# A change to a kernel

A Trainium2 kernel in Tile. Each change is traced through the code before it is run; then its result is given, and at the end why.

## The inputs

From the reference program:

~~~python
D_MODEL = 1024
BATCH = 1
SEQ = 256
DEPTH = 2
GRID_W = 64
CTX_LEN = 256
N_MIXERS = 2
CHUNK = 64
EPS = 1e-6
N_ADA = 6
M_HEADS = 4
M_DV = D_MODEL // M_HEADS
M_DK = M_DV // 2
M_CONV = 3
M_QK = M_HEADS * M_DK
M_V = M_HEADS * M_DV
M_PROJ = 2 * M_QK + 2 * M_V + 4 * M_HEADS
H_HEADS = 8
H_DK = 128
H_DV = D_MODEL // H_HEADS
H_K = H_HEADS * H_DK
H_V = H_HEADS * H_DV
H_PROJ = 3 * H_K + 2 * H_V
N_EXPERTS = 16
N_GROUPS = 4
E_PER_GROUP = N_EXPERTS // N_GROUPS
TOP_K = 2
D_EXPERT = 512
N_MLSTM = (DEPTH + 1) // 2
N_HGRN = DEPTH // 2
kernel_name = 'hybrid_mlstm_hgrn2_moe_dit'
_drawn_inputs = setup_inputs
def setup_inputs(seed: int = 0) -> dict:
    key = jax.random.key(seed)
    ks = iter(jax.random.split(key, 32))
    f32 = jnp.float32
    def w(shape, fan_in, scale=1.0):
        return (scale * fan_in ** -0.5) * jax.random.normal(next(ks), shape, f32)
    def gain(shape):
        return 1.0 + 0.05 * jax.random.normal(next(ks), shape, f32)
    def small(shape, s=0.02):
        return s * jax.random.normal(next(ks), shape, f32)
    forget_base = jnp.linspace(3.0, 6.0, M_HEADS, dtype=f32)
    zeros_h = jnp.zeros((M_HEADS,), f32)
    gate_base = jnp.concatenate([zeros_h, forget_base, zeros_h, forget_base])
    return {
        'x': jax.random.normal(next(ks), (BATCH, SEQ, D_MODEL), f32),
        'c': jax.random.normal(next(ks), (BATCH, D_MODEL), f32),
        'ctx': jax.random.normal(next(ks), (BATCH, CTX_LEN, D_MODEL), f32),
        'c_ctx': jax.random.normal(next(ks), (D_MODEL,), f32),
        'ada_w': w((DEPTH, D_MODEL, N_ADA * D_MODEL), D_MODEL, 0.5),
        'ada_b': small((DEPTH, N_ADA * D_MODEL)),
        'norm_mix_g': gain((DEPTH, D_MODEL)),
        'norm_ffn_g': gain((DEPTH, D_MODEL)),
        'final_g': gain((D_MODEL,)),
        'm_w_in': w((N_MLSTM, D_MODEL, M_PROJ), D_MODEL),
        'm_conv_w': w((N_MLSTM, M_CONV, 2 * M_QK), M_CONV),
        'm_conv_b': small((N_MLSTM, 2 * M_QK)),
        'm_gate_b': gate_base + small((N_MLSTM, 4 * M_HEADS), 0.1),
        'm_head_g': gain((N_MLSTM, M_V)),
        'm_w_out': w((N_MLSTM, M_V, D_MODEL), M_V),
        'h_w_in': w((N_HGRN, D_MODEL, H_PROJ), D_MODEL),
        'h_lower_bounds': small((DEPTH, 2 * H_K), 0.1),
        'h_head_g': gain((N_HGRN, H_V)),
        'h_w_out': w((N_HGRN, H_V, D_MODEL), H_V),
        'router_w': w((D_MODEL, N_EXPERTS), D_MODEL),
        'router_bias': small((N_EXPERTS,), 0.01),
        'e_w_gate': w((DEPTH, N_EXPERTS, D_MODEL, D_EXPERT), D_MODEL),
        'e_w_up': w((DEPTH, N_EXPERTS, D_MODEL, D_EXPERT), D_MODEL),
        'e_w_down': w((DEPTH, N_EXPERTS, D_EXPERT, D_MODEL), D_EXPERT),
    }
def setup_inputs(seed=0):
    import zlib
    import numpy as np
    out = dict(_drawn_inputs(seed))
    spreads = {}
    factors = {'m_conv_b': 8.0, 'm_head_g': 3.044, 'h_lower_bounds': 8.0, 'h_head_g': 2.81}
    for name, (base, spread) in spreads.items():
        noise = np.random.default_rng([zlib.crc32(name.encode()), seed]).standard_normal(out[name].shape)
        drawn = base * np.exp(spread * noise) if base else spread * noise
        out[name] = __import__('jax').numpy.asarray(drawn.astype(out[name].dtype))
    for name, factor in factors.items():
        out[name] = (out[name] * factor).astype(out[name].dtype)
    return out
~~~

## The kernel

This version passes the check below. Parts that the changes do not touch are left out, as marked.

~~~python
import math
from contextlib import ExitStack
import concourse.bass as bass
import concourse.tile as tile
from concourse import mybir
from concourse.masks import make_identity
import concourse._compat as _compat
def _warn_once_fixed(msg, *args, **kwargs):
    kwargs.pop("level", None)
_compat.warn_once_per_call_stack = _warn_once_fixed
_compat.log.warn_once_per_call_stack = _warn_once_fixed
FT = mybir.dt.float32
FR = mybir.dt.float32r
I32 = mybir.dt.int32
U32 = mybir.dt.uint32
AF = mybir.ActivationFunctionType
OP = mybir.AluOpType
# ... lines 18 to 22 left out
KT = 8
NE = 16
# ... lines 25 to 29 left out
class Net:
    def __init__(self, tc, st):
# ... lines 32 to 36 left out
        self.wk = st.enter_context(tc.tile_pool(name="wk", bufs=2))
# ... lines 38 to 40 left out
        self.plan, self.loaded, self.free = [], 0, 0
        self.queue, self.limit, self.later = [], None, []
        self.units, self.ready, self.la = [], [], 1
    def constants(self):
# ... lines 45 to 50 left out
        nc.gpsimd.affine_select(out=self.upper, in_=self.ones, pattern=[[1, 128]], compare_op=OP.is_gt,
                                fill=0.0, base=0, channel_multiplier=-1)
    def psum(self, tag, shape=(128, 512)):
        return self.ps.tile(list(shape), FT, name=tag, tag=tag, bufs={"mm": 4, "s": 2, "bc": 2}[tag])
    def add(self, key, src, shape, pool="p"):
        self.plan.append((key, src, shape, pool))
    def pump(self):
        while self.loaded < (len(self.plan) if self.limit is None else self.limit):
            key, src, shape, pool = self.plan[self.loaded]
# ... lines 60 to 62 left out
            if sum(1 for e in self.plan[self.free:self.loaded] if e[3] == pool) >= cap:
                return
            t = (self.wp if pool == "p" else self.wx).tile([128, 4096], FT, name="w", tag="w")
            v = t[:, 0:shape[0] * shape[1]].rearrange("p (k n) -> p k n", k=shape[0])
# ... lines 67 to 102 left out
    def split(self, w, pool=False):
# ... lines 104 to 107 left out
        sh = lambda t: t.rearrange("p (a b) -> p a b", b=w.shape[-1])
        nc.scalar.activation(sh(hi), w, AF.Copy)
# ... lines 110 to 114 left out
    def warm(self, n):
        p = self.psum("mm")
        for _ in range(n):
            self.nc.tensor.matmul(p, self.ident, self.ones[:, None, :].to_broadcast([128, 4, 128]), start=True, stop=True)
# ... lines 119 to 124 left out
    def vector_loads(self, c, c_ctx, norm_mix_g, norm_ffn_g, conv_w, conv_b, m_head_g, h_head_g, lower):
# ... lines 126 to 131 left out
        for a, src in (("c", c_ctx[None, :]), (1, c), ("nm", norm_mix_g), ("nf", norm_ffn_g), ("cw", conv_w),
# ... lines 133 to 138 left out
            eng.dma_start(R[o:o + src.shape[0]], src)
    def vectors(self, i):
# ... lines 141 to 145 left out
        if i == 0:
            nc.scalar.activation(self.cT[:, :, 0:2], p[:, :, 0:2], AF.Silu)
# ... lines 148 to 157 left out
    def ada_chunk(self, l, g, a, ada_w):
        self.add(("ada", l, g, a), [(slice(0, 2048), ada_w[l].rearrange("(a k p) n -> a p k n", k=2, p=128)[a][
            :, :, g * 2048:(g + 1) * 2048])], (2, 2048))
    def ada0_chunk(self, a, ada_w):
        self.add(("ada0", a), [(slice(v * 256, v * 256 + 256), ada_w[0].rearrange("(k p) n -> p k n", p=128)[
# ... lines 163 to 170 left out
    def ada0(self, norm):
        nc, ab = self.nc, self.ab0
        G = self.G1[0] = self.const.tile([128, 2, KT], FT, name="G01")
        for a in range(4):
# ... lines 175 to 181 left out
            m = self.wk.tile([128, 512], FT, name="mr", tag="t3")[:, 0:128]
# ... lines 183 to 186 left out
            x = slice(2 * a, 2 * a + 2)
            nc.vector.tensor_copy(self.modc[0][:, 0:2, :, x],
                                  p.rearrange("p (v t r) -> p v r t", v=2, t=2)[:, :, 0:2])
            nc.vector.scalar_tensor_tensor(G[:, :, x], self.modc[0][:, 1, :, x], 1.0,
                                           self.cols[:, None, x, norm].to_broadcast([128, 2, 2]),
# ... lines 192 to 201 left out
    def ada(self, l, g, ahead=None):
        nc = self.nc
        ab = self.bias.pop(0)
        if g == 2:
            ng = self.wk.tile([128, 512], FT, name="ng", tag="t3")[0:64]
# ... lines 207 to 212 left out
        m = self.wk.tile([128, 512], FT, name="mr", tag="t3")
# ... lines 214 to 234 left out
    def scaled(self, l, vec, g):
        o = self.const.tile([128, 2, KT], FT, name=f"G{l}{vec}")
        self.nc.vector.scalar_tensor_tensor(o, self.modc[l][:, vec], 1.0,
                                            self.cols[:, None, :, g].to_broadcast([128, 2, KT]),
# ... lines 239 to 252 left out
        return self.wk.tile([128, 256], mybir.dt.bfloat16, name="junk", tag="junk", bufs=1)[:, 0:n]
# ... lines 254 to 265 left out
    def normT(self, l, S, cols=False, dg=None):
# ... lines 267 to 301 left out
        def second(i, k2, f):
            sl = slice(i * 256, i * 256 + 256)
            nc.scalar.activation(hi[:, k2:k2 + 2, sl], f, AF.Copy)
# ... lines 305 to 318 left out
    def tok_proj(self, xT, js, ps):
        js = list(js)
        ps += [self.psum("mm") for _ in range((len(js) + 1) // 2)]
        for kk in range(0, KT, 4):
            u = self.unit()
            for i, j in enumerate(js):
                for k in range(4):
                    self.mm3(ps[i // 2][:, (i % 2) * 256:(i % 2) * 256 + 256],
                             [x[:, kk + k, j * 128:(j + 1) * 128] for x in xT], [x[:, k] for x in u],
# ... lines 328 to 341 left out
    def gate_bias(self, p):
# ... lines 343 to 345 left out
        nc.tensor.matmul(p, self.gb, self.ones[0:1, None, :].to_broadcast([1, 4, 128]), start=False, stop=False)
# ... lines 347 to 357 left out
    def m_chunk(self, w_in, h):
        src = w_in.rearrange("(k p) n -> p k n", p=128)
        self.add(("m", h), [(slice(d, d + n), src[:, :, o:o + n]) for d, o, n in
                            ((0, h * 128, 128), (128, 512 + h * 128, 128), (256, 1024 + h * 256, 256))], (KT, 512))
    def col_chunk(self, key, w, o):
        self.add(key, [(slice(0, 512), w.rearrange("(k p) n -> p k n", p=128)[:, :, o:o + 512])], (KT, 512))
    def gates(self, p):
# ... lines 365 to 369 left out
        nc.scalar.activation(z, p, AF.Copy)
# ... lines 371 to 377 left out
        def scan(out, x, f, b, op):
            for o, q, r, sl, init in ((0, f, f, slice(0, 512), 0.0), (32, b, b, slice(255, None, -1), 0.0),
                                      (32, b, b, slice(511, 255, -1), out[32:36, 0:1])):
# ... lines 381 to 396 left out
    def m_conv(self, h, a, p):
# ... lines 398 to 400 left out
        xs = self.wk.tile([128, 2, 256], FT, name="cx", tag="t2")
        nc.scalar.activation(xs.rearrange("p a b -> p (a b)"), p, AF.Copy)
# ... lines 403 to 408 left out
    def m_proj(self, h, hT, out, ys=None):
# ... lines 410 to 424 left out
        for i, p in enumerate(ps):
            nc.scalar.activation(V[:, 2 * i:2 * i + 2, 0:256], p.rearrange("p (j n) -> p j n", j=2), AF.Copy)
        for y in ys:
            nc.scalar.activation(y, y, AF.Silu)
# ... lines 429 to 440 left out
    def m_core(self, h, q, k, V, H):
        nc, mp = self.nc, self.mp
        nm, Wt, pos = [], [], ({}, {})
        for d in range(2):
            b = self.psum("bc", [128, 512])
            nc.tensor.matmul(b, self.ident[0:36, 32 * d + h:32 * d + h + 1].to_broadcast([36, 128]), self.nM,
                             start=True, stop=True)
            m = mp.tile([128, 4, 128], FT, name="nmask", bufs=2)
            nc.vector.tensor_tensor(m, b.rearrange("p (a b) -> p a b", a=4),
                                    self.neg[:, d][:, None, :].to_broadcast([128, 4, 128]), op=OP.add)
            nm.append((b, m))
            Wt.append(mp.tile([128, 10, 128], FT, name=f"W{d}", tag=f"W{d}"))
        for s in range(4):
# ... lines 454 to 457 left out
            for d in range(2):
                W = Wt[d]
# ... lines 460 to 463 left out
                for r0, r1 in self.runs([t for t in ts if t != s]):
                    nc.scalar.activation(W[:, at[r0]:at[r0] + r1 - r0],
                                         nm[d][0][:, r0 * 128:r1 * 128].rearrange("p (a b) -> p a b", b=128),
                                         AF.Exp, bias=a)
                nc.scalar.activation(W[:, at[s]], nm[d][1][:, s], AF.Exp, bias=a)
                for r0, r1 in self.runs(ts):
                    x = W[:, at[r0]:at[r0] + r1 - r0]
                    nc.vector.tensor_tensor(x, x, S[:, r0 * 128:r1 * 128].rearrange("p (a b) -> p a b", b=128),
                                            op=OP.mult)
        for t in range(4):
            if t % 2 == 0:
                yield
            for d in range(2):
# ... lines 477 to 486 left out
                if d == 0:
                    nc.scalar.activation(o, p[:, 0:256], AF.Copy, scale=r)
                else:
                    nc.vector.scalar_tensor_tensor(o, p[:, 0:256], r, o, op0=OP.mult, op1=OP.add)
    def gate(self, H, hT, js, func, heads, u):
# ... lines 492 to 498 left out
        for a, p in enumerate(ps):
            g = self.wk.tile([128, 512], FT, name="og", tag="t2")
# ... lines 501 to 507 left out
    def readout(self, H, nj, gcol, out, cols=False):
# ... lines 509 to 512 left out
        for k in range(KT):
# ... lines 514 to 523 left out
            nc.scalar.activation(a, p, AF.Copy, scale=g)
            nc.vector.scalar_tensor_tensor(b, p, g, a.bitcast(FT), op0=OP.mult, op1=OP.subtract)
    def out_proj(self, H, gcol, cols, S, g, l, side):
# ... lines 527 to 534 left out
        for u in range(4):
            x = slice(u * 256, (u + 1) * 256)
# ... lines 537 to 544 left out
            for j in range(nj):
                t = self.wk.tile([128, 512], FT, name="upd", tag="t3")[:, 0:256]
# ... lines 547 to 553 left out
    def router_T(self, S, ST, u):
        nc = self.nc
        nj = len(S)
        for k in (2 * u, 2 * u + 1):
# ... lines 558 to 560 left out
            nc.scalar.activation(ST[:, k], p[:, :nj * 128], AF.Copy)
# ... lines 562 to 566 left out
    def hgrn_consts(self):
# ... lines 568 to 587 left out
        sx, tx = [self.wk.tile([128, 512], I32, name=n, tag="t2")[:, 0:128] for n in ("sx", "tx")]
# ... lines 589 to 596 left out
        self.one255 = self.ones[:, 0:1].to_broadcast([128, 255])
    def h_chunk(self, w_in, h):
        src = w_in.rearrange("(k p) n -> p k n", p=128)
        self.add(("h", h), [(slice(a * 128, (a + 1) * 128), src[:, :, a * D + h * 128:a * D + (h + 1) * 128])
                            for a in range(3)], (KT, 384))
    def h_proj(self, h, hT, out):
# ... lines 603 to 605 left out
        T = hq.tile([128, 3, 256], FT, name="T", bufs=2)
# ... lines 607 to 609 left out
        for a in range(3):
# ... lines 611 to 617 left out
            if a == 0:
                nc.scalar.activation(q, p[:, 256:], AF.Silu)
# ... lines 620 to 623 left out
            s = self.wk.tile([128, 512], FT, name="sgm", tag="t2")
            nc.scalar.activation(s, p, AF.Sigmoid, scale=-1.0)
            f = self.wk.tile([128, 512], FT, name="fc", tag="t3")
            nc.scalar.activation(f[:, 0:256], s[:, 0:256], AF.Identity, scale=l1, bias=1.0)
            nc.scalar.activation(T[:, d], s[:, 256:], AF.Identity, scale=l1, bias=1.0)
            nc.scalar.activation(X[:, d, 0:256], s[:, 256:], AF.Copy, scale=om)
# ... lines 630 to 641 left out
    def h_core(self, h, pr, I, O):
# ... lines 643 to 645 left out
        hs = slice(h * 128, (h + 1) * 128)
# ... lines 647 to 649 left out
        def prep(a):
            hh = 1 << a
            nb = 256 // hh
            T = tl[-1]
            kq = kqs[a] = hq.tile([128, 512], FT, name="kq", bufs=4)
            nc.scalar.activation(view(kq, 0, [[2 * hh, nb], [hh, 2], [1, hh]]),
                                 view(X, 0, [[2 * hh, nb], [512 + hh, 2], [1, hh]]), AF.Copy)
# ... lines 657 to 663 left out
        def score(k_, q_):
            p = self.psum("s", [128, 2, 128])
            for j in range(2):
                t = slice(j * 128, (j + 1) * 128)
# ... lines 668 to 681 left out
        nc.scalar.activation(kt.rearrange("p a b -> p (a b)"), p, AF.Copy)
# ... lines 683 to 690 left out
        nc.scalar.activation(St.rearrange("p a b -> p (a b)"), p[:, 0:256], AF.Copy)
# ... lines 692 to 694 left out
        v.tensor_tensor(Ad, p, self.ident[:, None, :].to_broadcast([128, 2, 128]), op=OP.mult)
# ... lines 696 to 708 left out
        T = tl[-1]
# ... lines 710 to 712 left out
        nc.scalar.activation(qs[:, 0, 0:128], X[:, 1, 256:384], AF.Copy)
        nc.scalar.activation(qs[:, 1, 128:], X[:, 0, 384:512], AF.Copy)
# ... lines 715 to 719 left out
        nc.scalar.activation(view(A, 128, [[128, 2], [1, 128]]), p, AF.Copy)
# ... lines 721 to 723 left out
        for j in range(2):
            p = self.psum("bc", [128, 2, 128])[:, 0]
            t = slice(j * 128, (j + 1) * 128)
# ... lines 727 to 730 left out
            nc.scalar.activation(O[:, j, hs], p, AF.Copy)
    def moe_consts(self, router_w, router_bias):
# ... lines 733 to 738 left out
        it = self.wk.tile([128, 512], I32, name="it", tag="t2")
# ... lines 740 to 747 left out
        nc.vector.tensor_scalar(self.e512, ei[0:1, None, :].to_broadcast([1, 4, NE]), 512.0, None, op0=OP.mult)
# ... lines 749 to 752 left out
        self.blk = c.tile([1, 8, NE], FT, name="blk")
        nc.vector.tensor_copy(self.blk, bi.rearrange("p (b e) -> p b e", e=NE))
# ... lines 755 to 761 left out
    def router_consts(self, l):
# ... lines 763 to 767 left out
        for i in range(2):
            nc.vector.tensor_tensor(rwG[:, i], self.rw, G[:, i][:, :, None].to_broadcast([128, KT, 32]), op=OP.mult)
            for k in range(KT):
                nc.tensor.matmul(p[:, i], self.modc[l][:, 3, i, k:k + 1].to_broadcast([128, 128]), self.rw[:, k],
                                 start=k == 0, stop=k == KT - 1)
        nc.vector.tensor_copy(cst, p[:, :, 0:NE])
    def route(self, l, S, side, rows):
        nc, wk, mo, v = self.nc, self.h2p, self.mo, self.nc.vector
        J = len(S)
        T = self.T = J * 128
        pi = wk.tile([128, 2, J], I32, name="pi", bufs=1)
# ... lines 779 to 782 left out
        nc.scalar.activation(lg[:32 * J], self.lgT[:32 * J], AF.Copy)
# ... lines 784 to 794 left out
        def modulated(j):
            h = self.h2p.tile([128, D], FT, name=f"h2{j}")
            if j < 2:
                nc.scalar.activation(h, S[j], AF.Copy, scale=r[:, j:j + 1])
# ... lines 799 to 805 left out
        bc = lambda a: a[:, None, :].to_broadcast([128, J, NE])
# ... lines 807 to 816 left out
        v.tensor_tensor(f2(m2), hi[:, :, 0], hi[:, :, 1], op=OP.min)
        v.tensor_tensor(f2(m3), lo[:, :, 0], lo[:, :, 1], op=OP.max)
        v.tensor_tensor(m2, m2, m3, op=OP.max)
        v.tensor_tensor(gs, m1, m2, op=OP.add)
        def first_max(x, n, oh, rank):
            m = wk.tile([128, J], FT, name="fm", bufs=2)
            e = wk.tile([128, J, n], FT, name=f"fe{n}", bufs=2)
            mb = lambda: m[:, :, None].to_broadcast([128, J, n])
            v.tensor_reduce(m, x, axis=AX.X, op=OP.max)
            v.tensor_tensor(e, x, mb(), op=OP.is_ge)
            v.tensor_tensor(e, e, rank[:, None, :].to_broadcast([128, J, n]), op=OP.mult)
            v.tensor_reduce(m, e, axis=AX.X, op=OP.max)
            v.tensor_tensor(oh, e, mb(), op=OP.is_ge)
        goh, pen = m1, m2
        first_max(gs, 4, goh, self.erank[:, 0:4])
        v.tensor_scalar(pen, goh, -1.0, 1e30, op0=OP.add, op1=OP.mult)
        gb = lambda a: a[:, :, :, None].to_broadcast([128, J, 4, 4])
        s4 = sel.rearrange("p j (g e) -> p j g e", g=4)
        v.tensor_tensor(s4, s4, gb(goh), op=OP.mult)
        v.tensor_tensor(s4, s4, gb(pen), op=OP.add)
        oh = wk.tile([128, 2, J, NE], FT, name="oh", bufs=1)
        first_max(sel, NE, oh[:, 0], self.erank)
        v.scalar_tensor_tensor(sel, oh[:, 0], -4e30, sel, op0=OP.mult, op1=OP.add)
        first_max(sel, NE, oh[:, 1], self.erank)
        M = wk.tile([128, J, NE], FT, name="M", bufs=1)
        v.tensor_tensor(M, oh[:, 0], oh[:, 1], op=OP.add)
        p = self.psum("s", [128, 128])
        pp = p[:, :J * NE]
        nc.tensor.matmul(pp, self.upper, M.rearrange("p j e -> p (j e)"), start=True, stop=False)
        for j in range(J - 1):
            nc.tensor.matmul(p[:, (j + 1) * NE:J * NE].rearrange("p (j e) -> p j e", e=NE), self.ones,
                             M[:, j][:, None, :].to_broadcast([128, J - 1 - j, NE]), start=False, stop=False)
        nc.tensor.matmul(pp, self.ones[0:1], self.e512[:, :J].rearrange("p j e -> p (j e)"), start=False, stop=True)
        for j in range(J):
            nc.tensor.matmul(p[:, 64:64 + NE], self.ones, M[:, j], start=j == 0, stop=j == J - 1)
        x = wk.tile([128, 2, J, NE], FT, name="rx", bufs=2)
        w = wk.tile([128, 2, J], FT, name="rw", bufs=1)
        d = wk.tile([128, J], FT, name="rd", bufs=1)
        v.tensor_tensor(x, oh, s[:, None].to_broadcast([128, 2, J, NE]), op=OP.mult)
        v.tensor_reduce(w, x, axis=AX.X, op=OP.add)
        v.tensor_tensor(d, w[:, 0], w[:, 1], op=OP.add)
        v.reciprocal(d, d)
        v.tensor_tensor(w, w, d[:, None, :].to_broadcast([128, 2, J]), op=OP.mult)
        for j in range(2, J):
            modulated(j)
        x = wk.tile([128, 2, J, NE], FT, name="rx", bufs=2)
        v.tensor_tensor(x, oh, pp.rearrange("p (j e) -> p j e", e=NE)[:, None].to_broadcast([128, 2, J, NE]), op=OP.mult)
        qi = wk.tile([128, 2, J], I32, name="qi", bufs=1)
        qs = wk.tile([128, 2, J], I32, name="qs", bufs=1)
        with nc.allow_low_precision(reason="whole numbers below 2^13"):
            v.tensor_reduce(qi, x, axis=AX.X, op=OP.add)
        v.tensor_scalar(qs, qi, 63, None, op0=OP.bitwise_and)
        sf = wk.tile([128, 2, J], FT, name="qsf", bufs=1)
        cf = wk.tile([128, 2, J], FT, name="qcf", bufs=1)
        v.tensor_copy(sf, qs)
        v.scalar_tensor_tensor(cf, qs, -1.0, qi, op0=OP.mult, op1=OP.add)
        hp = self.h2p
        A = hp.tile([128, 2, J, 128], FT, name="A")
        kj = [(k, j) for k in range(2) for j in range(J)]
        p2 = self.psum("s", [128, 3, 128])
        for k, j in kj:
            v.tensor_scalar(A[:, k, j], self.iotaS, sf[:, k, j:j + 1], None, op0=OP.is_equal)
            B = hp.tile([128, 128], FT, name="B", bufs=4)
            v.tensor_scalar(B, self.iotaC, cf[:, k, j:j + 1], pb[:, k, j:j + 1], op0=OP.is_equal, op1=OP.mult)
            nc.tensor.matmul(p2[:, 0], A[:, k, j], B, start=(k, j) == kj[0], stop=(k, j) == kj[-1])
        ix = mo.tile([128, 2, NE * 8], I32, name="slotix", bufs=1)
        f0 = hp.tile([128, 128], FT, name="f0")
        f1 = hp.tile([128, 128], FT, name="f1")
        v.tensor_scalar(f0, p2[:, 0], float(T - 4096), -2.0 * T, op0=OP.is_ge, op1=OP.mult)
        v.tensor_scalar(f1, p2[:, 0], 2.0, self.half8, op0=OP.mult, op1=OP.add)
        v.tensor_tensor(ix[:, 0], f0, f1, op=OP.add)
        v.tensor_copy(ix[:, 1], f1)
        self.ix = ix.bitcast(U32)
        NB = T // 64
        fl = wk.tile([1, NB, NE], FT, name="flf", bufs=1)
        self.fl = mo.tile([1, NB, NE], I32, name="fl", bufs=1)
        self.lv = mo.tile([1, NE], I32, name="lv", bufs=1)
        self.anym = mo.tile([1, 1], I32, name="anym", bufs=1)
        v.tensor_tensor(fl, p[0:1, None, 64:64 + NE].to_broadcast([1, NB, NE]), self.blk[:, :NB], op=OP.is_gt)
        v.tensor_tensor(self.lv, fl[:, 1], fl[:, 2], op=OP.add)
# ... lines 897 to 902 stand in the diff
        v.tensor_scalar(self.tk, ix[:, 0], self.half, None, op0=OP.subtract)
        self.sw = mo.tile([128, 2, 128], FT, name="sw", bufs=1)
        def weights(i):
            sj = [(k, j) for k, j in kj if side[j] == i]
            for k, j in sj:
                B = hp.tile([128, 128], FT, name="B", bufs=4)
                v.tensor_scalar(B, self.iotaC, cf[:, k, j:j + 1], w[:, k, j:j + 1], op0=OP.is_equal, op1=OP.mult)
                nc.tensor.matmul(p2[:, 1 + i], A[:, k, j], B, start=(k, j) == sj[0], stop=(k, j) == sj[-1])
            nc.scalar.activation(self.sw[:, i], p2[:, 1 + i], AF.Copy)
        self.scat = []
        for e in range(self.AHEAD):
            self.gather(e, 0)
        for e in range(self.MORE):
            self.moves(self.gather, e)
        if 0 in side:
            weights(0)
        self.x0 = self.xpose(self.xtile(0, 0), 0)
        weights(1)
    NP, AHEAD, MORE = 3, 3, 2
    def moe_tiles(self):
# ... lines 923 to 929 stand in the diff
    def ytile(self, e, b):
        return self.yt[b][e % len(self.yt[b])]
    def gather(self, e, b, x=None):
        nc = self.nc
        a = e * 8 + b
        nc.gpsimd.indirect_dma_start(
            out=self.xtile(e, b) if x is None else x, out_offset=None,
            in_=self.H2.rearrange("t (h c) -> (t h) c", h=2),
            in_offset=bass.IndirectOffsetOnAxis(ap=self.ix[:, 0, a:a + 1], axis=0),
            bounds_check=2 * self.T - 1, oob_is_err=False)
    def scatter(self, e, b):
        c = e * 8 + b
        self.nc.gpsimd.memset(self.spacer, 0.0)
        i = self.nc.gpsimd.indirect_dma_start(
            out=self.F[self.l].rearrange("t (h c) -> (t h) c", h=2),
            out_offset=bass.IndirectOffsetOnAxis(ap=self.ix[:, 1, c:c + 1], axis=0),
            in_=self.ytile(e, b), in_offset=None,
            bounds_check=4 * self.T - 1, oob_is_err=False)
        for x in self.scat:
            self.tc.declare_no_dep(i.ins, x.ins, reason="rows of other tokens or choices")
        self.scat.append(i)
    def xpose(self, x, b):
        nc = self.nc
        p = self.psum("s" if b else "bc")
        for q in range(4):
            nc.tensor.transpose(p[:, q * 128:(q + 1) * 128], x[:, q * 128:(q + 1) * 128], self.ident)
# ... lines 956 to 996 stand in the diff
        return self.tc.Switch({eng[x][0]: eng[x][1].value_load(f, min_val=0, max_val=n - 1) for x in engines}, n)
    def moves(self, move, e, engines="g"):
        for arm in self.arms(self.lv[:, e:e + 1], 3, engines):
            for b in range(1, 1 + arm):
                move(e, b)
    def choice(self, e, b):
        c = e * 8 + b
        P = self.xtile(e + 1, b)[:, 0:self.T] if b < self.NP else self.xg[1][2][:, 0:self.T]
        self.nc.vector.tensor_scalar(P, self.it2, self.tk[:, c:c + 1], None, op0=OP.is_equal)
        return P
    def combine(self, e, b, y=None, P=None, after=None):
        nc = self.nc
        y = self.ytile(e, b) if y is None else y
        P = self.choice(e, b) if P is None else P
        for j, s in enumerate(self.S):
            for h in range(2):
                p = self.psum("s" if b else "mm")
                o = slice(64 * h, 64 * h + 64)
                nc.tensor.matmul(p, P[o, j * 128:(j + 1) * 128], y[o], start=True, stop=True)
                x = s[:, h * 512:(h + 1) * 512]
                nc.vector.tensor_tensor(x, x, p, op=OP.add)
            if after:
                after(j)
    def more(self, W, e, b):
        if b >= self.T // 64:
            return
        for arm in self.arms(self.fl[:, b, e:e + 1], 2, "gpav"):
            if arm == 1:
                if W is None:
                    W = []
                    for i, w in enumerate(self.ew):
                        n = w.shape[2]
                        t = self.xp.tile([128, 4096], FT, name=f"xw{i}").rearrange("p (k n) -> p k n", n=n)
                        self.nc.gpsimd.dma_start(t, w[e].rearrange("(k p) f -> p k f", p=128))
                        W.append(t)
                x, y = self.xg[2][0], self.yt[2][0]
                self.gather(e, b, x)
                a = self.gate_up(W, self.xpose(x, 1), 1)
                self.weigh(self.downM(W, self.downT(a, True), True), e, b, y)
                self.combine(e, b, y)
                self.more(W, e, b + 1)
    def blocks(self, W, e, b, a):
        if b + 1 == self.NP:
            self.weigh(self.downM(W, self.downT(a, True), True), e, b)
            return
        for arm in self.arms(self.fl[:, b + 1, e:e + 1], 2, "pav"):
            if arm == 0:
                self.weigh(self.downM(W, self.downT(a, b > 0), b > 0), e, b)
# ... lines 1045 to 1053 stand in the diff
        for e in range(NE):
            xT = nxt
            if e + self.AHEAD < NE:
                self.gather(e + self.AHEAD, 0)
            if e + self.MORE < NE:
                self.moves(self.gather, e + self.MORE)
            if e == NE - 1:
                self.limit = None
                self.it2 = self.xg[0][1].bitcast(I32)[:, 0:self.T]
                nc.gpsimd.iota(self.it2, pattern=[[2, self.T]], base=0, channel_multiplier=0)
            W = [self.take(("e", l, e, i)) for i in range(3)]
            a = self.gate_up(W, xT)
            if e + 1 < NE:
                nxt = self.xpose(self.xtile(e + 1, 0), 0)
            self.blocks(W, e, 0, a)
            if e + 1 < NE:
                self.scatter(e, 0)
                self.moves(self.scatter, e)
                self.done(3)
    def fence(self):
        self.nc.sync.dma_start(self.scr, self.xg[0][0][0:1, 0:1])
        self.limit = next(i for i, e in enumerate(self.plan) if e[0] == ("F", self.l, 0))
        self.pump()
    def moe_chunks(self, l, wg, wu, wd):
        r = lambda w: w.rearrange("(k p) f -> p k f", p=128)
        for i in range(3 * NE):
            e, m = divmod(i, 3)
            w = (wg, wu, wd)[m][l, e]
            n = w.shape[1]
            self.add(("e", l, e, m), [(slice(0, n), r(w))], (4096 // n, n), "p" if i % (NW + NX) < NW else "x")
        T = self.F[l].shape[0] // 2
        for c in range(T // 256):
            self.add(("F", l, c), [(slice((2 * j + k) * D, (2 * j + k + 1) * D),
                                    self.F[l][k * T + (2 * c + j) * 128:k * T + (2 * c + j + 1) * 128][:, None, :])
                                   for j in range(2) for k in range(2)], (1, 4096))
    def zero_rows(self, l):
        z = self.wk.tile([128, 512], FT, name="z", tag="t3")
        self.nc.gpsimd.memset(z, 0.0)
        o = self.F[l].rearrange("(p r) (h c) -> p (r h) c", p=128, c=512)
        self.nc.scalar.dma_start(o, z[:, None, :].to_broadcast(list(o.shape)))
    def moe_layer(self, l, S, side, pools, ew):
        nc = self.nc
        J = len(S)
        self.ew = [w[l] for w in ew]
        with ExitStack() as ph:
            self.mo = ph.enter_context(self.pool(f"mo{l}", 2))
            self.scr = self.dr.tile([1, 1], FT, name=f"scr{l}")
            self.g2 = {}
            for i in sorted(set(side)):
                t = self.g2[i] = self.mo.tile([128, 512], FT, name=f"g2{i}", bufs=1)
                for h in range(2):
                    nc.gpsimd.dma_start(t[64 * h:64 * h + 64], self.MD[l][i, 5 * D + h * 512:5 * D + (h + 1) * 512]
                                        .partition_broadcast(64))
            self.moe_tiles()
            self.l, self.S = l, S
            with self.pool(f"h2{l}", 1, "right") as self.h2p:
                self.route(l, S, side, self.rows)
            pools.close()
            with ExitStack() as wx:
                self.wx = wx.enter_context(self.pool(f"wx{l}", NX, "right"))
                self.fence()
                self.experts(l)
            self.wx = None
            self.done(3)
            fs = [self.take(("F", l, c))[:, 0].rearrange("p (j k d) -> p j k d", j=2, k=2) for c in range(J // 2)]
            fs = [f[:, j] for f in fs for j in range(2)]
            for j in range(J):
                for k in range(2):
                    (nc.gpsimd if j % 2 else nc.vector).tensor_tensor(S[j], S[j], fs[j][:, k], op=OP.add)
            P = self.choice(NE - 1, 0)
            with self.pool(f"xp{l}", 1, "right") as self.xp:
                for arm in self.arms(self.late, 2, "gpav"):
                    if arm == 1:
                        self.moves(self.combine, NE - 1, "pv")
                        for arm in self.arms(self.anym, 2, "gpav"):
                            if arm == 1:
                                for e in range(NE):
                                    self.more(None, e, self.NP)
            nc.scalar.preload_act_table(AF.Sqrt)
            self.warm(3)
            rs = []
            dg = self.wk.tile([128, J, 128], FT, name="dg", tag="t3")
            def after(j):
                if j > 1 or j == 1 and J == 2:
                    i = 2 * len(rs)
                    r = self.rstd(S[i:i + 2], D, [self.xg[1][k].bitcast(mybir.dt.bfloat16) for k in range(2)])
# ... lines 1140 to 1150 left out
def body(tc, x, c, ctx, c_ctx, ada_w, ada_b, norm_mix_g, norm_ffn_g, final_g, m_w_in, m_conv_w, m_conv_b, m_gate_b,
# ... lines 1152 to 1159 left out
    with ExitStack() as st:
# ... lines 1161 to 1169 left out
        for h in range(5):
            for a in range(4):
                if h < 4 and a == (1, 2, 2, 2)[h]:
                    if h < 3:
                        n.m_chunk(m_w_in[0], h + 1)
                    else:
                        n.col_chunk(("mo", 0), m_w_in[0], 2048)
                n.ada_chunk(*ada[h], a, ada_w)
        n.col_chunk(("mo", 1), m_w_in[0], 2560)
# ... lines 1179 to 1193 left out
        with ExitStack() as ph:
# ... lines 1195 to 1225 left out
            for h in range(2):
                n.add_units(("mo", h), n.tok_units(0) + n.tok_units(256))
# ... lines 1228 to 1310 left out
        with ExitStack() as ph:
# ... lines 1312 to 1328 left out
            I = n.hp.tile([128, 4, D], FT, name="I", tag="H")
            H = SS[0]
            for u in range(4):
# ... lines 1332 to 1334 left out
                for i, p in enumerate(ps):
                    nc.scalar.activation(I[:, 2 * i:2 * i + 2, u * 256:(u + 1) * 256],
                                         p.rearrange("p (j n) -> p j n", j=2), AF.Copy)
# ... lines 1338 to 1345 left out
            gates = [n.gate(H, hT, (2, 3), AF.Silu, 8, u) for u in range(4)]
# ... lines 1347 to 1377 left out
def kernel(**inputs):
# ... lines 1379 to 1383 left out
    for name in _INS:
        a = _np.ascontiguousarray(inputs[name])
        arrays[f"in_{name}_dram"] = a
        args.append(nc.dram_tensor(f"in_{name}_dram", a.shape, mybir.dt.from_np(a.dtype), kind="ExternalInput").ap())
# ... lines 1388 to 1392 left out
~~~

## The check

Each version is built for the chip and then run in the instruction-level simulator with its race detector on. The run must end, and the outputs must be finite and agree with the reference within bounds. A version can fail by a data race, a semaphore race, a deadlock, NaN or inf, wrong values, a read of memory that it has not written, or a refusal by the build. The simulator fills memory that was never written with NaN and refuses most reads of bytes that still belong to an earlier tile. Tile gives a tile its slot at its first write; tiles of one tag take their slots in the order in which the code first writes them, while other ready work may be reordered; a deadlock over slots is found when the kernel is built. The race detector takes semaphore waits and drains, with what follows from them, as order. Queue order serves between TensorE's matmuls and transposes, except in the row-tile case below; on another engine it does not order a compute instruction's write after an earlier compute instruction's read, whatever the distance. It also counts as data races, when nothing orders them, two engines on one PSUM bank and 32-partition quadrant, reads included; two matmuls from different row tiles of one tiling mode into one bank and quadrant; and two Pool instructions in which different Q7 cores both read or both write the same 16 partitions, the cores being counted from each operand's start partition. A wait on an engine's compute instruction covers its earlier compute instructions. Most reads of SBUF or PSUM bytes last written under another tensor's name are refused, padding included.

## Change 1, to the kernel above

~~~diff
--- before.py
+++ after.py
@@ -897,6 +897,10 @@
         with nc.allow_low_precision(reason="zero or one"):
             v.tensor_reduce(self.anym, fl[:, self.NP], axis=AX.X, op=OP.max)
         v.tensor_copy(self.fl, fl)
+        fh = wk.tile([1, NB, NE], FT, name="fhf", bufs=1)
+        self.fh = mo.tile([1, NB, NE], I32, name="fh", bufs=1)
+        v.tensor_scalar(fh, self.blk[:, :NB], 32.0, None, op0=OP.add)
+        v.tensor_tensor(self.fh, p[0:1, None, 64:64 + NE].to_broadcast([1, NB, NE]), fh, op=OP.is_gt)
         self.late = mo.tile([1, 1], I32, name="late", bufs=1)
         v.tensor_tensor(self.late, self.fl[:, 1, NE - 1:], self.anym, op=OP.max)
         self.tk = mo.tile([128, NE * 8], FT, name="tk", bufs=1)
@@ -923,7 +927,7 @@
         tiles = lambda name, n: [self.mo.tile([128, 512], FT, name=f"{name}{i}", bufs=1) for i in range(n)]
         self.xg = [tiles("xa", self.AHEAD + 1), tiles("xb", self.MORE + 1), tiles("xc", self.MORE + 1)]
         self.yt = [tiles("ya", 3), tiles("yb", 2), tiles("yc", 1)]
-        for x in sum(self.xg, []):
+        for x in sum(self.xg + self.yt[1:], []):
             self.nc.gpsimd.memset(x, 0.0)
     def xtile(self, e, b):
         return self.xg[b][e % len(self.xg[b])]
@@ -956,41 +960,56 @@
         xT = self.mo.tile([128, 4, 128], FT, name=f"xT{b}", bufs=1 if b else 2)
         nc.scalar.activation(xT.rearrange("p a b -> p (a b)"), p, AF.Copy)
         return xT
-    def gate_up(self, W, xT, arm=0):
+    def gate_up(self, W, xT, arm=0, few=False):
         nc = self.nc
         p = self.psum("s" if arm else "mm")
+        g = 32 if few else 64
+        n = 8 * g
         for k in range(KT):
-            x = xT[:, k % 4, (k // 4) * 64:(k // 4) * 64 + 64]
-            for i in range(2):
-                nc.tensor.matmul(p[64 * i:64 * i + 64], x, W[i][:, k], start=k == 0, stop=k == KT - 1)
-        a = self.mo.tile([64, 512], FT, name=f"sg{arm}", bufs=1)
-        nc.scalar.activation(a, p[0:64], AF.Silu)
-        nc.vector.tensor_tensor(a, a, p[64:128], op=OP.mult)
+            x = xT[:, k % 4, (k // 4) * 64:(k // 4) * 64 + g]
+            for i in range(0, 128, g):
+                nc.tensor.matmul(p[i:i + g, 0:n], x, W[i // 64][:, k, i * 8 % 512:i * 8 % 512 + n],
+                                 start=k == 0, stop=k == KT - 1)
+        a = self.mo.tile([64, 512], FT, name=f"sg{arm}", bufs=1)[:, 0:n]
+        nc.scalar.activation(a, p[0:64, 0:n], AF.Silu)
+        nc.vector.tensor_tensor(a, a, p[64:128, 0:n], op=OP.mult)
         return a
     def downT(self, a, arm=False):
         nc = self.nc
         pt = self.psum("s" if arm else "bc")
-        for f in range(4):
+        n = a.shape[1] // 128
+        for f in range(n):
             nc.tensor.transpose(pt[:, f * 64:(f + 1) * 64], a[:, f * 128:(f + 1) * 128], self.ident[:64, :64])
-        aT = self.wk.tile([128, 512], FT, name="aT", tag="t2")[:, 0:256].rearrange("p (a b) -> p a b", a=4)
-        nc.scalar.activation(aT, pt[:, 0:256].rearrange("p (a b) -> p a b", a=4), AF.Copy)
+        aT = self.wk.tile([128, 512], FT, name="aT", tag="t2")[:, 0:64 * n].rearrange("p (a b) -> p a b", a=n)
+        nc.scalar.activation(aT, pt[:, 0:64 * n].rearrange("p (a b) -> p a b", a=n), AF.Copy)
         return aT
     def downM(self, W, aT, arm=False):
         p = self.psum("s" if arm else "mm")
+        few = aT.shape[1] == 2
+        g = 32 if few else 64
+        n = 8 * g
         for f in range(4):
-            for h in range(2):
-                self.nc.tensor.matmul(p[64 * h:64 * h + 64], aT[:, f], W[2][:, f, h * 512:(h + 1) * 512],
+            x = aT[:, f % 2, f // 2 * 32:f // 2 * 32 + 32] if few else aT[:, f]
+            for i in range(128 // g):
+                self.nc.tensor.matmul(p[g * i:g * i + g, 0:n], x, W[2][:, f, i * n:(i + 1) * n],
                                       start=f == 0, stop=f == 3)
         return p
-    def weigh(self, p, e, b, y=None):
+    def weigh(self, p, e, b, y=None, few=False):
         v = self.nc.vector
         c = e * 8 + b
         y = self.ytile(e, b) if y is None else y
-        v.scalar_tensor_tensor(y, p, self.sw[:, 1, c:c + 1], self.g2[1], op0=OP.mult, op1=OP.mult)
+        part = [(slice(64 * h, 64 * h + 32), slice(256 * q, 256 * q + 256), slice(64 * h + 32 * q, 64 * h + 32 * q + 32))
+                for h in range(2) for q in range(2)] if few else [(slice(0, 128), slice(0, 512), slice(0, 128))]
+        z = self.wk.tile([128, 512], FT, name="ze", tag="t3") if 0 in self.g2 else None
+        for r, x, o in part:
+            q = p[o, 0:x.stop - x.start]
+            v.scalar_tensor_tensor(y[r, x], q, self.sw[r, 1, c:c + 1], self.g2[1][r, x], op0=OP.mult, op1=OP.mult)
+            if 0 in self.g2:
+                v.scalar_tensor_tensor(z[r, x], q, self.sw[r, 0, c:c + 1], self.g2[0][r, x], op0=OP.mult, op1=OP.mult)
         if 0 in self.g2:
-            z = self.wk.tile([128, 512], FT, name="ze", tag="t3")
-            v.scalar_tensor_tensor(z, p, self.sw[:, 0, c:c + 1], self.g2[0], op0=OP.mult, op1=OP.mult)
-            v.tensor_tensor(y, y, z, op=OP.add)
+            for h in range(0, 128, 64) if few else (0,):
+                r = slice(h, h + 32) if few else slice(0, 128)
+                v.tensor_tensor(y[r], y[r], z[r], op=OP.add)
     def arms(self, f, n, engines):
         nc = self.nc
         eng = dict(g=(ET.Pool, nc.gpsimd), p=(ET.PE, nc.tensor), a=(ET.Activation, nc.scalar), v=(ET.DVE, nc.vector))
@@ -1045,9 +1064,13 @@
             else:
                 x = self.xpose(self.xtile(e, b + 1), b + 1)
                 t = self.downT(a, b > 0)
-                a2 = self.gate_up(W, x, b + 1)
-                self.weigh(self.downM(W, t, b > 0), e, b)
-                self.blocks(W, e, b + 1, a2)
+                for many in self.arms(self.fh[:, b + 1, e:e + 1], 2, "pav"):
+                    a2 = self.gate_up(W, x, b + 1, not many)
+                    self.weigh(self.downM(W, t, b > 0), e, b)
+                    if many:
+                        self.blocks(W, e, b + 1, a2)
+                    else:
+                        self.weigh(self.downM(W, self.downT(a2, True), True), e, b + 1, few=True)
     def experts(self, l):
         nc, mo = self.nc, self.mo
         nxt = self.x0
~~~

### Trace

1. The diff, hunk by hunk.
 - `route`: new `fh` ("fhf", h2p, bufs=1, FT) and `self.fh` (mo, bufs=1, I32), both [1, NB, NE]; one more DVE read of PSUM `p` row 0, columns 64:80.
 - `moe_tiles`: Pool memset now also covers the two `yb` tiles and one `yc` tile.
 - `gate_up`: `few` gives g=32, n=256, four column tiles in one bank; the `sg` view is n wide.
 - `downT`: transpose count comes from `a.shape[1]`; aT view is 64*n wide (wk tag t2).
 - `downM`: `few` when `aT.shape[1] == 2`; four column tiles of 32.
 - `weigh`: `few` splits into four quadrant pieces; `z` (tag t3) is taken before the loop.
 - `blocks`: a nested Switch on `self.fh[:, b + 1, e:e + 1]`, on PE, ACT and DVE.

2. `fh`. `tensor_scalar(fh, self.blk[:, :NB], 32.0, None, op0=OP.add)` writes FT on one partition from `blk`, which `moe_consts` writes. Then `is_gt` compares the count in PSUM with it. There is one PSUM tensor input and one SBUF input, so the one-PSUM-input limit holds. The output is I32, and a compare yields 0 or 1; `self.lv` and `ix[:, 0]` are already written as I32 by `tensor_tensor` from FT inputs, outside any low-precision guard. Do the counts still sit in `p`? The tag "s" has 2 banks: `p`, then `p2`. The code up to the new line allocates no third "s", and afterwards `self.xpose(self.xtile(0, 0), 0)` uses "bc". The bank is held until the new read is done. `fl` uses the same count against `blk`, so `fh[b]` means count > blk[b] + 32. The values of `blk` are in left-out lines, but `NB = T // 64` and the slot split `bitwise_and` 63 put blocks at 64 slots.

3. Growth is 512 B per partition in `mo` and 512 B in h2p (8*16*4 at T=512). The total cannot be formed from the printed lines. The yt tiles already existed, so their memset adds no bytes.

4. `gate_up` with few, run for i = 0, 32, 64, 96. W index `i // 64` = 0, 0, 1, 1; column start `i * 8 % 512` = 0, 256, 0, 256. So p rows 0:32 hold gate columns 0:256, rows 32:64 gate 256:512, rows 64:96 up 0:256, rows 96:128 up 256:512. Can one `start` wipe another tile's sums? The Trainium skill's PSUM page says the zero region is the bank times the quadrants written; each tile writes exactly one quadrant, so at k=0 each clears only its own. All use K=128, so no two row tiles meet. The TensorE page allows output starts 0/32/64/96.
 With few false, g=64: i = 0, 64; the column start is 0 and then 512 % 512 = 0; n=512. This equals the old loop.
 The stationary slice at k=0 is columns 0:32 and at k=4 is 64:96 of xT: the first 32 slots of either input half. k=7 takes chunk 3, 64:96. Right.

5. Silu reads p[0:64, 0:256], and the multiply reads p[64:128, 0:256]. All are written. Row 32+s of `a` holds slot s, features 256:512, with its matching up value.

6. `downT`: n=2. f=0 transposes a[:, 0:128] to pt[:, 0:64]; f=1 goes to 64:128. aT[:, 0, 0:32] is features 0:128, aT[:, 0, 32:64] is 256:384, aT[:, 1, 0:32] is 128:256, aT[:, 1, 32:64] is 384:512. `downM` takes `aT[:, f % 2, f // 2 * 32:f // 2 * 32 + 32]`: f=0 (0, 0), f=1 (1, 0), f=2 (0, 32), f=3 (1, 32), which are chunks 0, 1, 2, 3 against W[2][:, f]. Output quadrant i holds output columns 256i to 256i+256. Does the pending full-width `t` go astray? Its a was 512 wide, so shape[1] is 4 and the full path is taken. A few-wide tile always gives 2.

7. `weigh` with few: (h, q) reads p[64h+32q : +32, 0:256] and writes y[64h:64h+32, 256q:+256]. Quadrant 2h+q holds columns 512h+256q, the layout that `combine` reads as half h. `sw[r]` and `g2[1][r, x]` both start at partition 64h, so the two SBUF operands share a quadrant; the PSUM operand may start elsewhere. The VectorE page's hang clause needs two SBUF tensor inputs in different quadrants, and there is at most one here. In the add, `y[r]` and `z[r]` start together. z rows 0:32 and 64:96 are written over both column halves before the add reads them, so nothing unwritten is read.

8. Rows 32:64 and 96:128 of y stay as they were in a few block. Who wrote them? For `yb` and `yc`, the new memset over `self.yt[1:]`, under the same tile, or an earlier expert's full `weigh`. A few block always has b+1 ≥ 1, so `ya`, not memset, is only written whole. The scatter reads all 128 rows. Empty slots have p2 = 0 and their index comes from `half8`, whose value is left out. The passing scatter has to drop empty slots by `bounds_check`, and the same slots (≥ 32 here) are empty. In `combine` the selector P is zero on such rows, and finite stale times zero is zero. The memset is what keeps NaN out. Its WAW with DVE's partial writes is a tracked dependency between instructions on one tile.

9. Branch meaning. `many` is 0 then 1. At 0, count ≤ 64(b+1)+32, so no later block exists, and skipping the recursion loses none. At 1 the old sequence runs. For b=1 the outcome is analogous with `sg2` and `yc`. Engines "pav" cover everything in both arms: matmuls, ACT copies and DVE; no Pool or DMA work is inside. Nesting reaches four Switches; `more` already nests from b = 3 to 7 beneath `late` and `anym`, so depth alone is no new demand.

10. Slots across the new Switch. `sg1` has bufs=1 and is allocated in both arms; the few arm's accessors end inside that arm, so the second arm finds it free. `t` (tag t2, bufs 2) is allocated before the Switch and read in both arms. Few arm at b=0: t plus one aT makes 2 slots. Many arm: `downM(W, t, ...)` is the last read of t and stands before `self.blocks(W, e, b + 1, a2)`; then t' and one more aT are needed, so the third aT reuses t's slot. Is t released by then? Its last accessor in trace order is the many arm's `downM`, ahead of any later aT, and a release depends on accessors, all of which are earlier. If a release had to stand after the inner Switch, t, t' and a third aT would exceed 2 slots. No printed line shows such a placement. This stays a residual risk, not a finding.

11. PSUM. `gate_up`, `downM` and `downT` use "mm" or "s" and "bc" as before, with at most two "s" live: in the few arm at b=0 the "s" tiles of gate_up, downT and downM follow one after another, each consumed by ACT or DVE. At b=1 `downM(W, t, True)` comes after gate_up's "s", whose readers precede. No cycle shows.

12. Weighing. Index algebra, PSUM quadrants, initialisation and branch logic all close. The riskiest new access is the full-tile scatter or combine read of a partly written `yb`/`yc`, closed by `for x in sum(self.xg + self.yt[1:], [])` with its memset. The main remaining doubt is the t2 slot held across the nested Switch, which would be a build-time deadlock. The forecast is a pass.

Verdict before the run: it passes the check (chance of passing: 75 in 100).

### Result

The version deadlocked.

~~~text
DeadlockException: Deadlock detected!
Tile aT_3879 (needed by I-3873, BassTileSwitchBlock from kernel.py::1061) is waiting for a slot of tag 't2' of pool 'wk' (bufs=2); only 1 of that tag's slots is held (by aT_3701), but this control-flow block can't start until as many are free as its body uses.
If the tiles on a line above must be live at the same time, raise bufs= for their tag or give some of them another tag.
  line 1412, in kernel: with tile.TileContext(nc) as tc:
~~~

## Trying a fix

Step 10 left this open: aT_3701 is likely the `t` from b=0, held for the whole `fh` Switch that reads it. The nested `fl` Switch at 1061 needs both t2 slots (t' and one aT), and one is free. Drawing `t` inside each arm frees it after `downM`, before `self.blocks`.

~~~diff
--- before.py
+++ after.py
@@ -1064,6 +1064,6 @@
             else:
                 x = self.xpose(self.xtile(e, b + 1), b + 1)
-                t = self.downT(a, b > 0)
                 for many in self.arms(self.fh[:, b + 1, e:e + 1], 2, "pav"):
+                    t = self.downT(a, b > 0)
                     a2 = self.gate_up(W, x, b + 1, not many)
                     self.weigh(self.downM(W, t, b > 0), e, b)
~~~

Each arm now makes and drops its own `t`, so no t2 tile is held when `self.blocks` opens the next Switch; the few arm needs at most two. `a` and `x` stay held over the inner Switch, but their tags sg and xT are numbered by block, so no nested tile wants them. No space is added. The remaining risk is a fault behind the deadlock: registers for the deeper nesting, or the 32-row pieces. Chance of passing: 80 in 100.

The patched version passed the check.

The pass bears out the cause: with `t` drawn inside each arm, ordering no longer deadlocks. The registers and the 32-row pieces that the forecast feared raised nothing here; the patched version was not run on a chip. The patch cures the fault and keeps all of change 1. It gives up having `downT`'s transposes and copy outside the `fh` Switch; they are now written once per arm. The message names two other mends, more `bufs` for the tag or another tag for one of the tiles.

## Why change 1 failed

A tile has one release, which depends on all its accessors, and a Switch is scheduled as a unit. A tile made outside a Switch and read in its arms is therefore held until the whole Switch ends. The message adds that a block cannot start until as many slots are free as its body uses. Before the change, `t` was made, read and released within one arm, ahead of `self.blocks`.

On a chip. The build stops while the instructions are being ordered, so no program exists and nothing reaches a chip.

The trace in hindsight. Step 10 went wrong. It described the fault exactly, "If a release had to stand after the inner Switch, t, t' and a third aT would exceed 2 slots", then set it aside with "No printed line shows such a placement". It assumed that the `many` arm's `downM`, being last in trace order, frees `t` at once.

The printed code showed otherwise: `t = self.downT(a, b > 0)` stands before `for many in ...`, and both arms execute `self.weigh(self.downM(W, t, b > 0), e, b)`. One release waiting on accessors in two arms cannot stand inside either arm. What had to be counted was the slots that a block must find free when it starts, not the aT tiles live in trace order.

Step 9's comparison with `more` holds for nesting depth alone, but it says nothing about slots. In `more` each downT result is consumed before `self.more(W, e, b + 1)`, with no Switch between allocation and last read, so it was no precedent for a tile held across one. Step 11's "No cycle shows" covered PSUM tags only. The patched version gives `t` the same shape as in `more`: made and read in one arm, ahead of the nested call.

To carry over. When a change wraps the readers of a tile in a new Switch while its allocation stays outside, count that tile's slot as held through the whole block, and add the slots of the same tag that the block's body needs, nested blocks included, since a block cannot start until as many are free as its body uses.
